# A change to a kernel

A Trainium2 kernel in Tile. Each change is traced through the code before it is run; then its result is given, and at the end why.

## The inputs

From the reference program:

~~~python
D_MODEL = 1024
BATCH = 1
SEQ = 256
DEPTH = 1
CONV_CH = 512
CONV_WIDTH = 31
N_HEADS = 8
N_KV_HEADS = 2
HEAD_DIM = 64
WINDOW = 128
ATTN_BLOCK = 128
N_GROUPS = 4
EXPERTS_PER_GROUP = 8
N_EXPERTS = N_GROUPS * EXPERTS_PER_GROUP
EXPERT_TOP_K = 2
D_FF_EXPERT = 512
MOE_BLOCK = 128
NORM_EPS = 1e-6
Q_DIM = N_HEADS * HEAD_DIM
KV_DIM = N_KV_HEADS * HEAD_DIM
IN_COLS = 2 * CONV_CH + Q_DIM + 2 * KV_DIM + 2 * D_MODEL
GRID_W = 64
CTX_LEN = 256
EPS = 1e-6
AXIS_ROPE_DIM = HEAD_DIM // 2
ROPE_THETA = 10000.0
Q_BLOCK = 128
HY_DIM = D_MODEL // 2
HY_ORDER = 2
HY_SHORT = 3
HY_EMB_BANDS = 16
HY_EMB_DIM = 1 + 2 * HY_EMB_BANDS
HY_FFN = 64
HY_FAST_DECAY = 0.3
HY_SLOW_DECAY = 1.5
HY_TARGET = 1e-2
Q_DIM_2 = N_HEADS * HEAD_DIM
KV_DIM_2 = N_KV_HEADS * HEAD_DIM
HY_COLS = (HY_ORDER + 1) * HY_DIM
GATE_COLS = 2 * D_MODEL
IN_COLS_2 = Q_DIM_2 + 2 * KV_DIM_2 + HY_COLS + GATE_COLS
PEER_HEADS = 8
PEER_N_KEYS = 128
PEER_N_EXPERTS = PEER_N_KEYS * PEER_N_KEYS
PEER_DK = 256
def setup_inputs(seed=0):
    out = dict(first_inputs(seed))
    for name, value in second_inputs(seed + 1).items():
        if name != "x":
            out[name + "_2"] = value
    return out
def setup_inputs(seed=0):
    import zlib
    import numpy as np
    out = dict(_drawn_inputs(seed))
    spreads = {}
    factors = {'g_mix': 2.696,
     'ln_conv_b': 3.033,
     'sinks': 3.08,
     'b_group': 4.952,
     'b_expert': 3.096,
     'norm_mix_g_2': 5.067,
     'norm_ffn_g_2': 23.96,
     'q_norm_g_2': 23.706,
     'k_norm_g_2': 27.862,
     'hy_conv_b_2': 4.854,
     'hf_b1_2': 5.451,
     'hf_b2_2': 5.047,
     'hf_b3_2': 3.728,
     'hf_freq_2': 8.0,
     'final_norm_g_2': 7.849,
     'b_dw': 3.029,
     'ln_conv_g': 4.182}
    for name, (base, spread) in spreads.items():
        noise = np.random.default_rng([zlib.crc32(name.encode()), seed]).standard_normal(out[name].shape)
        drawn = base * np.exp(spread * noise) if base else spread * noise
        out[name] = __import__('jax').numpy.asarray(drawn.astype(out[name].dtype))
    for name, factor in factors.items():
        out[name] = (out[name] * factor).astype(out[name].dtype)
    return out
~~~

## The kernel

This version passes the check below. Parts that the changes do not touch are left out, as marked.

~~~python
import math
from contextlib import ExitStack
import numpy as np
import concourse.bass as bass
import concourse.tile as tile
from concourse import mybir
F32 = mybir.dt.float32
F32R = mybir.dt.float32r
BF = mybir.dt.bfloat16
I32 = mybir.dt.int32
U32 = mybir.dt.uint32
AF = mybir.ActivationFunctionType
OP = mybir.AluOpType
AX = mybir.AxisListType
PSUM = bass.MemoryType.PSUM
DRAM = bass.MemoryType.DRAM
D = 1024
S = 256
# ... lines 19 to 32 left out
class K:
# ... lines 34 to 37 left out
    def __init__(self, tc, A, out, dbg=None):
        self.tc, self.nc, self.A, self.out, self.dbg = tc, tc.nc, A, out, dbg or {}
        self.n = 0
    def T(self, pool, shape, dt=F32, tag=None, bufs=None):
        self.n += 1
        nm = f"{tag or 't'}_{self.n}"
        kw = {"bufs": bufs} if bufs else {}
        return pool.tile(list(shape), dt, name=nm, tag=tag or nm, **kw)
    def ps(self, dt=F32):
        return self.T(self.pp, [128, 512], dt, "ps")
    def wload(self, src, shape, eng=None):
# ... lines 49 to 54 stand in the diff
        n = 1
        for s in shape:
            n *= s
        v = t[:, :n]
        if len(shape) == 2:
            v = v.rearrange("p (a b) -> p a b", a=shape[0])
        (eng or self.nc.sync).dma_start(v, src)
        return v
    def wsplit(self, w, o=None):
        shp = list(w.shape)
        if o:
            hi, lo = o
        else:
            hi = self.T(self.hp, shp, F32R, "hi")
            lo = self.T(self.hp, shp, F32R, "lo")
        ins = self.nc.scalar.activation(hi, w, AF.Copy)
        self.last_split = self.nc.vector.tensor_tensor(lo, w, hi.bitcast(F32), op=OP.subtract)
        if self.holds:
            h = self.holds.pop(0)
            if h:
                self.after(ins, h[0])
                self.after(self.last_split, h[1])
        return hi, lo
    def after(self, ins, prev):
        self.tc.add_manual_dep(ins.ins, prev.ins.name, mybir.DependencyInfo(
            mybir.DependencyClass.NoSync, mybir.DependencyReason.DATA), reason="issue order")
    def behind(self, ins, n=12):
        for q in reversed(self.nc.cur_bb.bb.instructions):
            if q is not ins.ins and q.engine == ins.ins.engine:
# ... lines 84 to 88 left out
    def split(self, pool, src, tag, bufs=None):
        shp = list(src.shape)
        hi = self.T(pool, shp, F32R, tag + "h", bufs)
        lo = self.T(pool, shp, F32R, tag + "l", bufs)
        self.nc.scalar.activation(hi, src, AF.Copy)
        self.nc.vector.tensor_tensor(lo, src, hi.bitcast(F32), op=OP.subtract)
        return hi, lo
    def mm3(self, ps, ah, al, bh, bl, first, last):
        mm = self.nc.tensor.matmul
        ins = mm(ps, ah, bh, start=first, stop=False)
        if self.pe_hold:
            self.after(ins, self.pe_hold)
            self.pe_hold = None
        mm(ps, ah, bl, start=False, stop=False)
        mm(ps, al, bh, start=False, stop=last)
    def rsqrt(self, pool, src, scale, shape, eps=EPS, tag=None):
        nc = self.nc
        v = self.T(pool, shape, F32, (tag or "rsq") + "v", 2)
        y = self.T(pool, shape, F32, (tag or "rsq") + "y", 2)
        nc.vector.tensor_scalar(v, src, scale, eps, op0=OP.mult, op1=OP.add)
        m = self.mhalf
        n = 1
        for s in shape[1:]:
            n *= s
        m = m[:, :n]
        if len(shape) == 3:
            m = m.rearrange("p (a b) -> p a b", a=shape[1])
# ... lines 116 to 137 left out
    def build(self):
        tc, nc, A = self.tc, self.nc, self.A
        with ExitStack() as es:
            keep = es.enter_context(tc.tile_pool(name="keep", bufs=1))
            self.keep = keep
            self.wA = es.enter_context(tc.tile_pool(name="wA", bufs=4))
            self.hp = es.enter_context(tc.tile_pool(name="hp", bufs=3))
# ... lines 145 to 151 left out
            def pool(st, name, bufs=1):
                return st.enter_context(tc.tile_pool(name=name, bufs=bufs, reuse_waits="tile"))
# ... lines 154 to 209 left out
    def xT(self, pool, x3, rstd, sc, bi, tag, xr=None, f=None, both=False, x32=None, early=(0,), behind=None):
# ... lines 211 to 218 left out
        if both:
            hl = self.T(pool, [128, 8, 2, S], F32R, tag)
            hi, lo = hl[:, :, 0], hl[:, :, 1]
        else:
            hi = self.T(pool, [128, 8, S], F32R, tag + "h")
            lo = self.T(pool, [128, 8, S], F32R, tag + "l")
# ... lines 225 to 232 left out
        holds = [(ia, iv) if e else None for e in early]
        pairs = []
        for k in range(8):
            a, p = k % 2, pv[k % 4][:, k // 4, :]
            if bi:
# ... lines 238 to 247 left out
                if a:
                    iv = nc.vector.tensor_tensor(lo[:, k - 1:k + 1, :], f, hi[:, k - 1:k + 1, :].bitcast(F32),
                                                 op=OP.subtract)
            else:
                ia = nc.scalar.activation(hi[:, k, :], p, AF.Copy, scale=sc(k))
                iv = nc.vector.scalar_tensor_tensor(lo[:, k, :], p, sc(k), hi[:, k, :].bitcast(F32),
# ... lines 254 to 256 left out
        self.holds = holds + [pairs[q] for q in self.HQ]
# ... lines 258 to 278 left out
    def col_tile(self, src, xh, xl, nk=8):
# ... lines 280 to 283 left out
        wh, wl = self.wsplit(w)
# ... lines 285 to 296 left out
    def ada(self):
        nc, A, keep, l1 = self.nc, self.A, self.keep, self.l1
# ... lines 299 to 302 left out
        nc.scalar.activation(th, cc, AF.Tanh, scale=0.5)
# ... lines 304 to 342 left out
    def ada_vec(self, lo, hi, n, parts=(), i0=0):
# ... lines 344 to 354 left out
        nc.scalar.activation(th, self.scb, AF.Tanh, scale=0.5)
        nc.vector.scalar_tensor_tensor(self.scb, th, 1.0, self.scb, op0=OP.add, op1=OP.mult)
    def ada2(self):
        nc, m = self.nc, self.modT
        for s in range(32):
            w = self.wload(self.A["adat"][s], [1024])
            ins = nc.vector.scalar_tensor_tensor(w, w, 0.5, self.scb, op0=OP.mult, op1=OP.mult,
                                                 accum_out=m[:, 16 + s, 0:1])
# ... lines 363 to 376 left out
    def mix1(self):
        nc, m1, A = self.nc, self.m1, self.A
        ws = A["ws1"]
        wi = [0]
# ... lines 381 to 386 left out
        x32 = self.T(m1, [128, 8, S], F32, "x32")
        xh, xl = self.xT(m1, self.h, rstd, lambda k: self.cv("g_mix", k), None, "x", x32=x32, early=(1,))
# ... lines 389 to 392 left out
        acc = self.T(m1, [128, 4, S], F32, "acc")
# ... lines 394 to 396 left out
        def conv():
            for j, i in [(j, 2 * i2 + a) for i2 in range(2) for j in range(31) for a in range(2)]:
# ... lines 399 to 404 left out
                else:
                    ins = nc.vector.scalar_tensor_tensor(acc[:, i, :], vt[:, i, j:j + S], self.cv("w_dw", o),
# ... lines 407 to 434 left out
        wh, wl = self.wsplit(w)
# ... lines 436 to 444 left out
        for j in range(16):
            src = nxt().rearrange("p (k c) -> p k c", k=8)
# ... lines 447 to 465 left out
        for _ in lg:
            pass
        for jj in range(4):
            wc = self.wsplit(self.wload(nxt(), [1024]))
# ... lines 470 to 481 left out
    def proj(self, w, a, xh, xl):
        p = self.ps()[:, :S]
        wh = w[0].rearrange("p (k c) -> p k c", k=4)
        wl = w[1].rearrange("p (k c) -> p k c", k=4)
# ... lines 486 to 499 left out
    def tokmajor_out(self, nxt, mh, ml, fin, more):
        def part(w, kk, t, p):
            wh, wl = w
# ... lines 503 to 519 left out
    def conv_ln(self, acc):
# ... lines 521 to 526 left out
        ps = self.ps()[:, :S]
# ... lines 528 to 530 left out
        nc.scalar.activation(mu, ps, AF.Copy, scale=1.0 / 512)
        d = acc
        nc.vector.tensor_tensor(d, acc, mu[:, None, :].to_broadcast([128, 4, S]), op=OP.subtract)
        sq = self.T(m1, [128, 4, S], F32, "xxr")
# ... lines 535 to 564 left out
    def attn1(self, qT, kT, v):
        nc, m1, A = self.nc, self.m1, self.A
# ... lines 567 to 571 left out
        for n in range(2):
# ... lines 573 to 601 left out
            for h in range(8):
                nc.scalar.activation(sc[:, h, :nk], sc[:, h, :nk], AF.Exp, bias=nm[:, h:h + 1],
                                     accum_out=sm[:, h:h + 1])
# ... lines 605 to 636 left out
    def moe(self):
        nc, me, A = self.nc, self.me, self.A
# ... lines 639 to 655 left out
        L = self.T(me, [128, 2, 36], F32, "L")
# ... lines 657 to 660 left out
        xh = self.T(me, [128, 2, D], F32R, "xnh")
        xl = self.T(me, [128, 2, D], F32R, "xnl")
# ... lines 663 to 668 left out
        def v(shape, dt=F32):
            return self.T(me, [128] + shape, dt)
        tt, ts = nc.vector.tensor_tensor, nc.vector.tensor_scalar
        G = L[:, :, 0:4]
        gm, gs, pg, gx = v([2]), v([2]), v([2]), v([2])
        gd, ge, gq = v([2, 4]), v([2, 4]), v([2, 4])
        nc.vector.tensor_reduce(gm, G, axis=AX.X, op=OP.max)
        tt(gd, G, gm[:, :, None].to_broadcast([128, 2, 4]), op=OP.subtract)
        nc.scalar.activation(ge, gd, AF.Exp)
        nc.vector.tensor_reduce(gs, ge, axis=AX.X, op=OP.add)
        nc.vector.reciprocal(pg, gs)
        ts(gq, gd, 0.0, None, op0=OP.is_ge)
        tt(gq, gq, self.rev4[:, None, :].to_broadcast([128, 2, 4]), op=OP.mult)
        nc.vector.tensor_reduce(gx, gq, axis=AX.X, op=OP.max)
# ... lines 683 to 697 left out
        ts(gs, w1, 1.0, None, op0=OP.add)
# ... lines 699 to 708 left out
        tt(W, W, W2, op=OP.add)
        tt(M, M, M2, op=OP.add)
# ... lines 711 to 725 left out
        nc.vector.tensor_reduce(cmax, cnt, axis=AX.X, op=OP.max)
# ... lines 727 to 734 left out
        def experts(lo, hi, pre=None):
# ... lines 736 to 770 left out
        self.wi = 0
        self.wpools = pools + self.early
        self.wrap = pools
        experts(0, 28)
        for _ in bg:
            pass
        pools = self.wpools
        self.wi = 0
        pre = [self.up_load(*gu(28), kq) for kq in range(4)]
        self.wpools = pools[-3:]
        self.overflow(many, wg, wu, wd)
        self.wpools, self.wi = pools, 8
# ... lines 783 to 787 left out
    def overflow(self, many, wg, wu, wd):
        nc, me = self.nc, self.me
        tt, ts, stt = nc.vector.tensor_tensor, nc.vector.tensor_scalar, nc.vector.scalar_tensor_tensor
# ... lines 791 to 833 left out
    def gather(self, R4, W4):
        nc, me = self.nc, self.me
        tt = nc.vector.tensor_tensor
        n = R4.shape[2]
        sh = [128, 2, n, 64]
# ... lines 839 to 856 left out
    def selw(self, sw, i, n=2):
# ... lines 858 to 862 left out
        for o in range(2):
            for t in range(2):
                src = sw[:, t, i:i + 2, :] if o == 0 and n == 2 else s2[:, t]
# ... lines 866 to 869 left out
        nc.vector.tensor_reduce(w, p, axis=AX.X, op=OP.add)
# ... lines 871 to 924 left out
    def background(self):
        nc, A, l1, hp = self.nc, self.A, self.l2, self.hp
        bp = self.bp
        tt, ts, stt = nc.vector.tensor_tensor, nc.vector.tensor_scalar, nc.vector.scalar_tensor_tensor
# ... lines 929 to 931 left out
        for t in range(2):
            c = self.T(hp, [128, D], F32, "hi")
            nc.scalar.dma_start(c, A["ctx"][t * 128:(t + 1) * 128, :])
            sq = self.T(hp, [128, D], F32, "lo")
# ... lines 936 to 969 left out
        sq = self.T(bp, [128, 2, 128], F32, "sn", 1)
# ... lines 971 to 1014 left out
        for o in range(2):
# ... lines 1016 to 1020 left out
            w4 = self.T(hp, [64, 2, 512], F32, "hi")
# ... lines 1022 to 1044 left out
            for i in range(5):
                src = df if i in (2, 3) else sm
# ... lines 1047 to 1054 left out
    def mix2(self):
        nc, m2, A, h = self.nc, self.m2, self.A, self.h
        tt, ts, stt = nc.vector.tensor_tensor, nc.vector.tensor_scalar, nc.vector.scalar_tensor_tensor
        ws = A["ws2"]
        wi = [0]
# ... lines 1060 to 1067 left out
        for t in range(2):
# ... lines 1069 to 1079 left out
            last = nc.gpsimd.tensor_tensor(rs[:, o], v[:, o], self.mhalf[:, o], op=OP.pow)
        xh, xl = self.xT(m2o, h, rs, lambda k: self.ma[:, 0, k:k + 1], lambda k: self.modT[:, k, 0:1], "x", early=(1,))
# ... lines 1082 to 1092 left out
        for u in range(4):
            wh, wl = self.wsplit(self.wload(nxt().rearrange("p (k c) -> p k c", k=2), [2, 512]))
# ... lines 1095 to 1102 left out
        for u in range(2):
            wh, wl = self.wsplit(self.wload(nxt().rearrange("p (k c) -> p k c", k=4), [4, 256]))
# ... lines 1105 to 1158 left out
        for _ in ag:
# ... lines 1160 to 1168 left out
        for _ in hg:
            pass
        hh, hl = self.hy
        for jj in range(4):
            wh = self.wsplit(self.wload(nxt(), [1024]))
# ... lines 1174 to 1180 left out
        self.wpools = [(self.wA, "wA")]
        self.px = self.rpool("px")
# ... lines 1183 to 1193 left out
    def attn2(self, qk, rope):
        nc, m2 = self.nc, self.m2
        tt, ts, stt = nc.vector.tensor_tensor, nc.vector.tensor_scalar, nc.vector.scalar_tensor_tensor
# ... lines 1197 to 1201 left out
        for t in range(2):
            sq = self.T(m2, [128, 1024], F32, ("x1t", "x2T")[t])[:, :640]
# ... lines 1204 to 1209 left out
        for t in range(2):
# ... lines 1211 to 1214 left out
            rt = self.T(m2, [128, 1024], F32, ("x1t", "x2T")[t])[:, :640]
# ... lines 1216 to 1224 left out
        for _ in range(4):
# ... lines 1226 to 1239 left out
        def scores(n, j):
# ... lines 1241 to 1250 left out
            for s in range(2):
                nc.scalar.activation(P[:, s, :], pp[s], AF.Exp, scale=0.125, bias=mx[:, s:s + 1],
                                     accum_out=sm[:, s:s + 1])
# ... lines 1254 to 1265 left out
        def values(n, j, pT):
# ... lines 1267 to 1272 left out
            sl = slice(n * 128, (n + 1) * 128)
            nc.scalar.activation(ah[:, j, sl], po, AF.Copy)
            tt(al[:, j, sl], po, ah[:, j, sl].bitcast(F32), op=OP.subtract)
        units = [(n, j) for n in range(2) for j in range(4)]
        P, pT = {}, {}
        for i in range(len(units) + 3):
            if i > 2:
                values(*units[i - 3], pT.pop(i - 3))
            if 1 < i <= len(units) + 1:
                pT[i - 2] = turn(P.pop(i - 2))
# ... lines 1283 to 1286 left out
    def hyena(self, vt, x1t, x2T, FT, IV):
        nc, m2 = self.nc, self.m2
        tt = nc.vector.tensor_tensor
        src = vt
        for o in range(2):
            kf = self.kf[o]
            Y = self.T(self.m2o, [128, 4, 512], F32, "xxr")
            for i in range(2):
                U = []
                for f in (i, 2 + i):
                    p = self.ps()
                    for t in range(2):
                        nc.tensor.matmul(p, FT[:, t, f * 128:(f + 1) * 128], src[:, t, :], start=t == 0, stop=t == 1)
                    U.append(p)
# ... lines 1301 to 1305 left out
                tt(Y[:, i, :], Y[:, i, :], t1, op=OP.subtract)
# ... lines 1307 to 1311 left out
            if o == 0:
# ... lines 1313 to 1319 left out
                src = y1
            else:
                hh = self.T(m2, [128, 4, S], F32R, "hyh")
                hl = self.T(m2, [128, 4, S], F32R, "x1t")
                self.hy = hh, hl
                for c in range(4):
                    p = self.ps()[:, :S]
                    for f in range(4):
                        nc.tensor.matmul(p, Y[:, f, c * 128:(c + 1) * 128], IV[:, f, :], start=f == 0, stop=f == 3)
                    z = self.T(m2, [128, S], F32, "z", 3)
                    tt(z, p, x2T[:, c, :], op=OP.mult)
                    nc.scalar.activation(hh[:, c, :], z, AF.Copy)
                    tt(hl[:, c, :], z, hh[:, c, :].bitcast(F32), op=OP.subtract)
# ... lines 1333 to 1345 stand in the diff
        self.xm = self.xT(px, self.x2, self.rs2, lambda k: self.ma[:, 2, k:k + 1], lambda k: self.modT[:, 24 + k, 0:1],
                          "xm", xr=self.m2o, f=self.m2o, both=True, early=(0, 0, 1), behind=self.last_x2)
        self.x2d = self.T(self.dp, [S, D], F32, "x2d")
        self.nc.sync.dma_start(self.x2d.rearrange("(t p) d -> p t d", p=128), self.x2)
    def peer(self):
        nc, A = self.nc, self.A
        tt, ts, stt = nc.vector.tensor_tensor, nc.vector.tensor_scalar, nc.vector.scalar_tensor_tensor
        xm = self.xm
        xh, xl = xm[:, :, 0], xm[:, :, 1]
        N0, ND = self.NG, self.ND
        B = self.T(self.pb, [128, 128, ND], F32, "B")
        Bf = B.rearrange("p c s -> p (c s)")
        kt = []
        self.iotb = self.T(self.rt, [128, 640], BF, "iotb")
        nc.vector.tensor_copy(self.iotb[:, 0:128], self.iota)
        nc.vector.tensor_copy(self.iotb[:, 128:640].rearrange("p (e a) -> p e a", a=4),
                              self.iota[:, :, None].to_broadcast([128, 128, 4]))
        Sc = Bf[:, 128 * ND - 4096:].rearrange("p (m t n) -> p m t n", m=16, t=2)
        rg = self.routing([Bf[:, 128 * ND - 8192 + 2048 * t:128 * ND - 6144 + 2048 * t] for t in range(2)], Sc)
        late = None
        def score(m, q, kt):
            p = self.ps()[:, :S]
            for t in range(2):
                nc.tensor.matmul(p[:, t * 128:(t + 1) * 128], q[:, t * 128:(t + 1) * 128], kt, start=True, stop=True)
# ... lines 1370 to 1375 stand in the diff
            if m % 8 == 0:
                kt = self.wload(A["keysT"][:, m * 128:(m + 8) * 128].rearrange("p (m n) -> p m n", m=8), [8, 128])
            if m in first:
                p = first[m]
            else:
                p = self.col_tile(A["wq"][m].rearrange("p (k c) -> p k c", k=8), xh, xl)
            q = self.T(self.rt, [128, S], F32, "qp", 2)
            nc.scalar.activation(q, p, AF.Copy)
# ... lines 1384 to 1452 stand in the diff
            for t in range(2):
                for a in range(2):
                    nc.tensor.transpose(p[:, t, a * 128:(a + 1) * 128], oT[b // 2][:, 2 * b % 4 + a, t * 128:(t + 1) * 128],
                                        self.ident)
            d = slice(b * 256, (b + 1) * 256)
            tt(x2[:, :, d], x2[:, :, d], p, op=OP.add)
        def squares(b):
            d = slice(b * 256, (b + 1) * 256)
            for t in range(2):
                nc.scalar.activation(sq[:, :S], x2[:, t, d], AF.Square, accum_out=ss[:, t, b:b + 1])
            e = nc.vector if b == 3 else nc.gpsimd
            e.tensor_tensor(x2[:, :, d], x2[:, :, d], gn[:, None, d].to_broadcast([128, 2, S]), op=OP.mult)
# ... lines 1465 to 1480 stand in the diff
                rows(k // 2 - 1)
        squares(2)
        rows(3)
        squares(3)
        s2 = self.T(self.rt, [128, 2], F32, "r7")
        nc.vector.tensor_reduce(s2, ss, axis=AX.X, op=OP.add)
        rs = self.rsqrt(self.rt, s2, 1.0 / D, [128, 2])
        for t in range(2):
# ... lines 1489 to 1564 stand in the diff
        NC = self.NC
        x2s = self.T(self.px, [128, 2 * D], F32, "x2")
        off = [0]
        def carve(n):
            off[0] += n
            return x2s[:, off[0] - n:off[0]]
        def heads(x):
            return x.rearrange("p (h j) -> p h j", h=8)
        names = {n: heads(carve(128)) for n in ("rv0", "rv1", "ri0", "ri1", "pu", "pf", "ra", "rb", "rc")}
# ... lines 1574 to 1597 stand in the diff
            half = halves[t].bitcast(BF).rearrange("p (h x) -> p h x", h=16)
            for i in range(2):
                nc.vector.tensor_copy(ix[i], iu[i])
            o = 0
            for a in range(8):
                n = self.NB[a]
                tt(cand[:, :, o:o + n], v[1][:, :, 0:n], v[0][:, :, a:a + 1].to_broadcast([128, 8, n]), op=OP.add)
                o += n
                if a % 4 == 3:
                    yield
            tt(cand[:, :, o:o + 8], v[0][:, :, 8:16], v[1][:, :, 0:1].to_broadcast([128, 8, 8]), op=OP.add)
            best = names["rv0"]
            pu = names["pu"].bitcast(U32)
            for hd in range(8):
                s = cand[:, hd, :]
                for r in range(2):
                    o = slice(8 * r, 8 * r + 8)
                    nc.vector.max(best[:, hd, o], s)
                    nc.vector.max_index(pu[:, hd, o], best[:, hd, o], s)
                    if r == 0:
                        nc.vector.match_replace(s, best[:, hd, o], s, -3.0e38)
                if hd % 2:
# ... lines 1620 to 1622 left out
            st = [sum(self.NB[:i]) for i in range(9)]
            ts(fa, p, float(st[1]), None, op0=OP.is_ge)
            for i in range(2, 8):
                stt(fa, p, float(st[i]), fa, op0=OP.is_ge, op1=OP.add)
            yield
            ts(fb, p, float(st[8] - 1), 0.0, op0=OP.subtract, op1=OP.max)
            tt(bf["a"], fa, fb, op=OP.add)
            ts(fb, p, float(st[1]), float(self.NB[0] // self.NB[1]), op0=OP.is_ge, op1=OP.mult)
            for i in range(2, 9):
                stt(fb, p, float(st[i]), fb, op0=OP.is_ge, op1=OP.add)
                if i < 8 and self.NB[i] != self.NB[i - 1]:
                    ts(fb, fb, float(self.NB[i - 1] // self.NB[i]), None, op0=OP.mult)
                if i == 4:
                    yield
            stt(fc, fb, -float(self.NB[7]), p, op0=OP.mult, op1=OP.add)
            ts(fb, p, float(st[8]), 0.0, op0=OP.subtract, op1=OP.max)
            tt(bf["b"], fc, fb, op=OP.subtract)
            yield
            for i, (rk, e) in enumerate((("a", "e0"), ("b", "e1"))):
                oh = half[:, 8 * i:8 * i + 8, :].rearrange("p h (j a) -> p h j a", j=16)
                for q in range(2):
                    h = slice(4 * q, 4 * q + 4)
                    sh = [128, 4, 16, 16]
                    tt(oh[:, h], i16.to_broadcast(sh), bf[rk][:, h, :, None].to_broadcast(sh), op=OP.is_equal)
                    yield
                tt(oh, oh, ix[i][:, :, None, :].to_broadcast([128, 8, 16, 16]), op=OP.mult)
# ... lines 1649 to 1654 left out
            tt(best, best, b0[:, :, None].to_broadcast([128, 8, 16]), op=OP.subtract)
            nc.scalar.activation(best, best, AF.Exp)
            nc.vector.tensor_reduce(b0, best, axis=AX.X, op=OP.add)
            nc.vector.reciprocal(b0, b0)
            tt(best, best, b0[:, :, None].to_broadcast([128, 8, 16]), op=OP.mult)
# ... lines 1660 to 1673 left out
    def gbuild(self, B):
        nc = self.nc
        tt = nc.vector.tensor_tensor
        gx = self.T(self.px, [128, 2 * D], F32, "x2")
# ... lines 1678 to 1681 left out
        sh = [128, 2, 128, 4]
# ... lines 1683 to 1709 left out
def _f(a):
    return np.ascontiguousarray(a, dtype=np.float32)
# ... lines 1712 to 1715 left out
def _consts():
# ... lines 1717 to 1721 left out
    lo, hi = math.log(1e-2) / 1.5, math.log(1e-2) / 0.3
# ... lines 1723 to 1753 left out
def _prep(I):
    P = {}
# ... lines 1756 to 1761 left out
    q = w[:, 1024:1536].reshape(D, 2, 4, 64)
    for j in range(4):
        tiles.append(_col(q[:, :, j, :].reshape(D, 128), 8))
    for o in range(1536, 3840, 128):
        tiles.append(_col(w[:, o:o + 128], 8))
    wc, wa = I["w_conv_out"][0], I["w_attn_out"][0]
    wa = wa.reshape(2, 4, 64, D).transpose(1, 0, 2, 3).reshape(512, D)
    for w in (wa, wc):
        for jj in range(4):
            tiles.append(_col(w[:, jj * 256:(jj + 1) * 256], 4))
    def rows(w):
        return [_col(w[kk * 256:(kk + 1) * 256, c * 512:(c + 1) * 512], 2) for c in range(2) for kk in range(4)]
    tiles += rows(I["w_out"][0])
    P["ws1"] = _f(np.stack(tiles))
    cv = np.zeros((128, NCV), np.float32)
    def put(name, a):
        o, n = _CV[name]
        assert a.shape[1] == n, (name, a.shape)
        cv[:a.shape[0], o:o + n] = a
    put("g_mix", _vec(I["g_mix"][0]))
    put("b_dw", _vec(I["b_dw"][0]))
    put("w_dw", I["w_dw"][0, :, 0, :].reshape(31, 4, 128).transpose(2, 1, 0).reshape(128, 124))
    put("ln_g", _vec(I["ln_conv_g"][0]))
    put("ln_b", _vec(I["ln_conv_b"][0]))
    put("g_ffn", I["g_ffn"][0].reshape(128, 8))
    put("norm_mix", _vec(I["norm_mix_g_2"][0]))
    put("norm_ffn", _vec(I["norm_ffn_g_2"][0]))
    put("hcw", I["hy_conv_w_2"][0].reshape(3, 12, 128).transpose(2, 1, 0).reshape(128, 36))
# ... lines 1790 to 1793 left out
    put("cc", np.concatenate([_vec(I["c_2"][0]), _vec(I["c_ctx_2"])], 1))
    P["cvec"] = cv
    P["rvec"] = _f(np.concatenate([I["sinks"][0], I["b_group"][0], I["b_expert"][0], I["q_norm_g_2"][0],
                                   I["k_norm_g_2"][0]])[None])
    P["ada"] = _f(np.stack([_col(I["ada_w_2"][0][kk * 256:(kk + 1) * 256, b * 512:(b + 1) * 512], 2)
                            for b in range(4) for kk in range(4)]))
    P["adat"] = _f(I["ada_w_2"][0][:, 2 * D:].T.reshape(32, 128, D))
    P["crow"] = _f(I["c_2"])
    P["iota"] = np.arange(128, dtype=np.float32)[None]
    P["tri"] = _f(np.triu(np.ones((128, 128)), 1))
    P["wr"] = _f(np.concatenate([I["w_group"][0], I["w_expert"][0]], 1).reshape(128, 8, 36))
    for n in ("w_gate", "w_up", "w_down"):
        P[n] = _f(I[n][0])
    P["ctx"] = _f(I["ctx_2"].reshape(S, D))
    w2 = I["w_in_2"][0]
    P["wkv2"] = _f(np.stack([_col(w2[:, 512:640], 8), _col(w2[:, 640:768], 8)]))
    z, F, FK, IV, dec = _consts()
    P["zT"], P["dftk"], P["decay"] = z, FK, dec
    hw = np.zeros((64, 192), np.float32)
    hw[:33, 0:64] = I["hf_w1_2"][0]
    hw[:, 64:128] = I["hf_w2_2"][0]
    hw[:, 128:192] = I["hf_w3_2"][0]
    P["hfw"] = hw
    P["hfw4"] = _f(I["hf_w4_2"][0])
    P["skip"] = _f(I["hy_skip_2"][0])
    P["dft"], P["idft"] = F, IV
    P["rope"] = _rope()
    wq = I["peer_wq_2"][0]
    P["wq"] = _f(np.stack([_col(wq[:, m * 128:(m + 1) * 128], 8) for m in range(16)]))
# ... lines 1823 to 1833 stand in the diff
    tiles = rows_k(q2, 2) + rows_k(w2[:, 512:768], 4)
    for o in range(768, 4352, 128):
        tiles.append(_col(w2[:, o:o + 128], 8))
    wa, wh = I["w_attn_out_2"][0], I["w_hy_out_2"][0]
    wa = wa.reshape(2, 4, 64, D).transpose(1, 0, 2, 3).reshape(512, D)
    for w in (wa, wh):
        for jj in range(4):
            tiles.append(_col(w[:, jj * 256:(jj + 1) * 256], 4))
    tiles += rows(I["w_out_2"][0])
    P["ws2"] = _f(np.stack(tiles))
    P["ident"] = np.eye(128, dtype=np.float32)
# ... lines 1845 to 1848 left out
    sl = np.array([2.0 ** (-(h + 1)) for h in range(8)], np.float32)
    P["alibi"] = _f(np.where(ok[:, None, :], -(sl[None, :, None] * rel[:, None, :].astype(np.float32)), NEG))
    return P
def kernel(**inputs):
# ... lines 1853 to 1856 left out
    args = {n: nc.dram_tensor(f"in_{n}_dram", list(a.shape), mybir.dt.from_np(a.dtype), kind="ExternalInput").ap()
            for n, a in arrays.items()}
    out = nc.dram_tensor("out_0_dram", [S, D], F32, kind="ExternalOutput").ap()
    with tile.TileContext(nc, schedule_with_timeline_sim=True) as tc:
        K(tc, args, out).build()
    r = _run(nc, [{f"in_{n}_dram": a for n, a in arrays.items()}], core_ids=[0])
    return np.asarray(r.results[0]["out_0_dram"]).reshape(1, S, D)
~~~

## The check

Each version is built for the chip and then run in the instruction-level simulator with its race detector on. The run must end, and the outputs must be finite and agree with the reference within bounds. A version can fail by a data race, a semaphore race, a deadlock, NaN or inf, wrong values, a read of memory that it has not written, or a refusal by the build. The simulator fills memory that was never written with NaN and refuses most reads of bytes that still belong to an earlier tile. Tile gives a tile its slot at its first write; tiles of one tag take their slots in the order in which the code first writes them, while other ready work may be reordered; a deadlock over slots is found when the kernel is built.

## Change 1, to the kernel above

~~~diff
--- before.py
+++ after.py
@@ -49,6 +49,12 @@
         pools = self.wpools
         p, tag = pools[self.wi % len(pools)]
         self.wi += 1
+        if p is None:
+            v = tag[:, :math.prod(shape)]
+            if len(shape) == 2:
+                v = v.rearrange("p (a b) -> p a b", a=shape[0])
+            (eng or self.nc.sync).dma_start(v, src)
+            return v
         if self.wrap and self.wi == len(pools):
             self.wpools, self.wrap, self.wi = self.wrap, None, 0
         t = self.T(p, [128, 1024], F32, tag)
@@ -1333,13 +1339,11 @@
                     yield
     NB = [16, 8, 8, 4, 4, 2, 2, 2] + [1] * 8
     NC = sum(NB)
-    C0 = 66
-    NG = 32
-    GG = 128 // NG
-    GJ = -(-128 // GG)
-    GP = GG * NG
-    GU = ()
-    GV = [c for c in range(125) if c % 7 < 4]
+    C0 = 40
+    NS, GN = 3, 32
+    GG = 128 // GN
+    GJ = 128 // GG
+    NG = NS * GN
     ND = S - NG
     def peer_in(self):
         px = self.px
@@ -1370,6 +1374,7 @@
             nc.scalar.activation(Sc[:, m], p.rearrange("p (t n) -> p t n", t=2), AF.Copy)
         first = dict(enumerate(self.col_group([A["wq"][m].rearrange("p (k c) -> p k c", k=8) for m in range(self.NF)],
                                               xh, xl)))
+        x32 = self.T(self.px, [128, 8, S], F32, "x32")
         for m in range(16):
             if m > 2:
                 next(rg, 0)
@@ -1384,69 +1389,76 @@
             if late:
                 score(*late)
             late = (m, q, kt[:, m % 8, :])
+            if m == 4:
+                tt(x32, xh.bitcast(F32), xl.bitcast(F32), op=OP.add)
         score(*late)
         for _ in range(3):
             next(rg)
-        self.expand(xh, xl)
+        self.expand(x32)
+        w4 = self.T(self.px, [128, 4, 1024], F32, "xm")
+        self.wpools = [(self.wA, "wA")] * 4 + [(self.hp, "hi")] * 3 + [(self.hp, "lo")] * 3
+        self.wpools += [(None, w4[:, i, :]) for i in range(4)]
+        self.wi = 0
         gb = ga = None
         tau = 0
+        self.sums = []
         def act(c, tau, p):
-            z = self.T(self.rt, [128, ND], F32, "qz", 2)
-            nc.scalar.activation(z, p[:, 1], AF.Copy)
-            tt(z, p[:, 0], z, op=OP.add)
             if tau < ND:
-                nc.scalar.activation(B[:, c, tau:], z[:, tau:], AF.Gelu_apprx_tanh)
+                nc.scalar.activation(B[:, c, tau:], p[:, tau:], AF.Gelu_apprx_tanh)
             if tau:
                 g = self.T(self.rt, [128, ND], F32, "qp", 2)
-                a = nc.scalar.activation(g[:, :tau], z[:, :tau], AF.Gelu_apprx_tanh)
-                self.last_up = a, tt(B[:, c, :tau], B[:, c, :tau], g[:, :tau], op=OP.mult)
+                nc.scalar.activation(g[:, :tau], p[:, :tau], AF.Gelu_apprx_tanh)
+                tt(B[:, c, :tau], B[:, c, :tau], g[:, :tau], op=OP.mult)
+        nj = self.NS * self.GJ
+        def gathers(n):
+            nonlocal ga
+            if ga is None:
+                if not self.picked:
+                    return
+                ga = self.gathered()
+                self.g0, self.gn = n, 0
+            while self.gn < (n - self.g0) * nj // (252 - self.g0):
+                next(ga, 0)
+                self.gn += 1
         for c in range(128):
             if c < self.C0:
-                if c % 3 < 2:
+                for _ in range(2 if c < 12 else 1):
                     next(rg, 0)
             else:
                 if c == self.C0:
                     for _ in rg:
                         pass
                     gb = self.gbuild(B)
-                    ga = self.gathered()
                 want = (c - self.C0 + 1) * ND // (128 - self.C0)
                 while tau < want:
                     gb(tau // 4, c)
                     tau += 4
-                if c in self.GU:
-                    next(ga, 0)
-            wh, wl = self.wsplit(self.wload(A["ut"][c].rearrange("p (k e) -> p k e", k=8), [8, 128]))
-            p = self.ps()[:, :2 * ND].rearrange("p (a t) -> p a t", a=2)
+            gathers(c)
+            w = self.wload(A["ut"][c].rearrange("p (k e) -> p k e", k=8), [8, 128])
+            p = self.ps()[:, :ND]
             for k in range(8):
-                nc.tensor.matmul(p, wh[:, k, :], xm[:, k, :, N0:], start=k == 0, stop=False)
-                nc.tensor.matmul(p[:, 0], wl[:, k, :], xm[:, k, 0, N0:], start=False, stop=k == 7)
+                nc.tensor.matmul(p, w[:, k, :], x32[:, k, N0:], start=k == 0, stop=k == 7)
             act(c, tau, p)
         self.x2 = x2 = self.T(self.px, [128, 2, D], F32, "x2")
         nc.sync.dma_start(x2, self.x2d.rearrange("(t p) d -> p t d", p=128))
-        acc = [self.ps().rearrange("p (a t) -> p a t", a=2) for _ in range(8)]
-        both = self.T(self.px, [128, 8, 2, S], F32R, "xm").rearrange("p k a t -> p (k a t)")
-        wb = both[:, :8 * ND].rearrange("p (c a t) -> p c a t", c=4, a=2)
-        def parts(c):
-            vh, vl = self.wsplit(self.wload(A["v"][c], [1024]))
-            w = wb[:, c % 4]
-            nc.scalar.activation(w[:, 0], B[:, c, :], AF.Copy)
-            tt(w[:, 1], B[:, c, :], w[:, 0].bitcast(F32), op=OP.subtract)
-            return vh, vl, w
-        def prod(c, k, vh, vl, w):
-            d = slice(k * 128, (k + 1) * 128)
-            nc.tensor.matmul(acc[k][:, :, N0:], vh[:, d], w, start=c == 0, stop=False)
-            nc.tensor.matmul(acc[k][:, 0, N0:], vl[:, d], w[:, 0], start=False, stop=c == 127)
+        acc = [self.ps()[:, :S] for _ in range(8)]
+        def prod(c, k, w):
+            nc.tensor.matmul(acc[k][:, N0:], w[:, k * 128:(k + 1) * 128], B[:, c, :], start=c == 0, stop=c == 127)
+        def summed(s, k):
+            nc.tensor.matmul(acc[k][:, s * self.GN:(s + 1) * self.GN], self.sums[s][:, k * 128:(k + 1) * 128], self.sel,
+                             start=False, stop=False)
+        ns = 0
         for c in range(126):
-            if c in self.GV and c > 2:
-                next(ga, 0)
-            self.holds = [self.last_up] * 8 if 0 < c < 4 else []
-            w = parts(c)
+            gathers(128 + c)
+            w = self.wload(A["v"][c], [1024])
             for k in range(8):
-                prod(c, k, *w)
-        last = [(c,) + parts(c) for c in range(126, 128)]
-        gn = self.T(self.wA, [128, 1024], F32, "wA")
-        nc.sync.dma_start(gn, A["fnorm"].to_broadcast([128, D]))
+                prod(c, k, w)
+            if c > 1 and ns < len(self.sums):
+                for k in range(8):
+                    summed(ns, k)
+                ns += 1
+        last = [(c, self.wload(A["v"][c], [1024])) for c in range(126, 128)]
+        gn = self.wload(A["fnorm"].to_broadcast([128, D]), [1024])
         ss = self.T(self.rt, [128, 2, 4], F32, "r6")
         def rows(b):
             p = self.ps().rearrange("p (t d) -> p t d", t=2)
@@ -1465,16 +1477,20 @@
         for _ in ga:
             pass
         g2 = self.modT[:, 40:48, 0]
-        sq = self.T(self.gp, [128, D], F32, "g")
-        oT = [self.T(self.gp, [128, D], F32, "g").rearrange("p (k t) -> p k t", k=4) for _ in range(2)]
+        sq = self.T(self.gp, [128, 2 * D], F32, "g")
+        oT = self.T(self.gp, [128, 2 * D], F32, "g").rearrange("p (i k t) -> p i k t", i=2, k=4)
+        oT = [oT[:, i] for i in range(2)]
         for k in range(8):
-            d = slice(k * 128, (k + 1) * 128)
             o = oT[k // 4][:, k % 4]
-            nc.tensor.matmul(acc[k][:, 1, 0:N0], self.xd[0:self.GP, d], self.sel[0:self.GP], start=False, stop=False)
             for w in last:
-                prod(w[0], k, *w[1:])
-            nc.scalar.activation(o, acc[k][:, 1], AF.Copy, scale=g2[:, k:k + 1])
-            stt(o[:, N0:], acc[k][:, 0, N0:], g2[:, k:k + 1], o[:, N0:], op0=OP.mult, op1=OP.add)
+                if w[0] == 127:
+                    for s in range(ns, self.NS):
+                        summed(s, k)
+                prod(w[0], k, w[1])
+            if k % 2:
+                nc.scalar.activation(o, acc[k], AF.Copy, scale=g2[:, k:k + 1])
+            else:
+                ts(o, acc[k], g2[:, k:k + 1], None, op0=OP.mult)
             if k > 1 and k % 2 == 0:
                 if k > 3:
                     squares(k // 2 - 2)
@@ -1489,76 +1505,73 @@
             nc.scalar.activation(x2[:, t, 0:512], x2[:, t, 0:512], AF.Copy, scale=rs[:, t:t + 1])
             ts(x2[:, t, 512:], x2[:, t, 512:], rs[:, t:t + 1], None, op0=OP.mult)
             nc.sync.dma_start(self.out[t * 128:(t + 1) * 128, :], x2[:, t, :])
-    def expand(self, xh, xl):
+    def expand(self, x32):
         nc = self.nc
-        P, G, n = self.GP, self.GG, self.NG
-        self.xd = self.T(self.rt, [128, D], F32, "xd")
-        w = self.T(self.gp, [128, D], F32, "g")[:, 0:8 * P].rearrange("p (k m) -> p k m", k=8)
-        sh = [128, 8, G, n]
-        nc.vector.tensor_tensor(w.rearrange("p k (g t) -> p k g t", g=G),
-                                xh[:, :, None, 0:n].bitcast(F32).to_broadcast(sh),
-                                xl[:, :, None, 0:n].bitcast(F32).to_broadcast(sh), op=OP.add)
-        for hf in range(2):
-            p = self.ps()
-            for kk in range(4):
-                nc.tensor.transpose(p[0:P, kk * 128:(kk + 1) * 128], w[:, 4 * hf + kk, :], self.ident)
-            nc.scalar.activation(self.xd[0:P, hf * 512:(hf + 1) * 512], p[0:P], AF.Copy)
+        n, G = self.GN, self.GG
+        self.picked = False
+        self.gx = [self.T(self.rt, [128, D], F32, "xd%d" % s) for s in range(self.NS)]
+        for s in range(self.NS):
+            w = self.T(self.gp, [128, 2 * D], F32, "g")[:, 0:D].rearrange("p (k g t) -> p k g t", k=8, g=G)
+            nc.gpsimd.tensor_copy(w, x32[:, :, None, s * n:(s + 1) * n].to_broadcast([128, 8, G, n]))
+            for hf in range(2):
+                p = self.ps()
+                for kk in range(4):
+                    nc.tensor.transpose(p[:, kk * 128:(kk + 1) * 128],
+                                        w[:, 4 * hf + kk].rearrange("p g t -> p (g t)"), self.ident)
+                nc.scalar.activation(self.gx[s][:, hf * 512:(hf + 1) * 512], p, AF.Copy)
     def picks(self, e0, e1, w):
         nc = self.nc
-        n, J = self.NG, self.GJ
-        t = self.T(self.gp, [128, D], F32, "g")
+        n, J = self.GN, self.GJ
+        t = self.T(self.gp, [128, 2 * D], F32, "g")
         f, wc, idi = t[:, 0:128], t[:, 128:256], t[:, 256:384].bitcast(I32)
-        self.gi = self.T(self.rt, [128, J], I32, "gi")
-        self.gw = self.T(self.rt, [128, J], F32, "gw")
-        self.ga = self.T(self.rt, [128, J], F32, "ga")
-        nc.vector.memset(self.gw, 0.0)
-        nc.vector.memset(self.ga, 0.0)
-        nc.vector.scalar_tensor_tensor(f[0:n], e1[0:n], 128.0, e0[0:n], op0=OP.mult, op1=OP.add)
-        nc.vector.tensor_copy(idi[0:n], f[0:n])
-        nc.vector.tensor_copy(wc[0:n], w[0:n])
-        for g in range(self.GG):
-            m = min(J, 128 - g * J)
-            for d, s in ((self.gi, idi), (self.gw, wc)):
-                nc.scalar.dma_start(d[g * n:(g + 1) * n, 0:m], s[0:n, g * J:g * J + m])
+        self.gi = self.T(self.rt, [128, self.NS, J], I32, "gi")
+        self.gw = self.T(self.rt, [128, self.NS, J], F32, "gw")
+        self.ga = self.T(self.rt, [128, self.NS, J], F32, "ga")
+        nc.vector.scalar_tensor_tensor(f, e1, 128.0, e0, op0=OP.mult, op1=OP.add)
+        nc.vector.tensor_copy(idi, f)
+        nc.vector.tensor_copy(wc, w)
+        for s in range(self.NS):
+            for d, q in ((self.gi, idi), (self.gw, wc)):
+                for g in range(self.GG):
+                    nc.scalar.dma_start(d[g * n:(g + 1) * n, s, :], q[s * n:(s + 1) * n, g * J:(g + 1) * J])
+        self.sel = self.T(self.rt, [128, n], F32, "gsel")
+        nc.scalar.dma_start(self.sel, self.A["sel"])
+        self.picked = True
     def gathered(self):
         nc, A = self.nc, self.A
-        tt, stt = nc.vector.tensor_tensor, nc.vector.scalar_tensor_tensor
-        n, J, P = self.NG, self.GJ, self.GP
-        todo = [(tab, j) for tab in ("u", "v") for j in range(J)]
-        buf = {}
-        def used(j):
-            return n * sum(g * J + j < 128 for g in range(self.GG))
-        def fetch():
-            if todo:
-                tab, j = todo.pop(0)
-                t = self.T(self.gp, [128, D], F32, "g")
-                buf[tab, j] = t
-                m = used(j)
-                nc.gpsimd.indirect_dma_start(out=t[0:m], out_offset=None,
-                                             in_=A[tab + "r"], in_offset=bass.IndirectOffsetOnAxis(ap=self.gi[0:m, j:j + 1], axis=0))
-        for _ in range(3):
-            fetch()
-        for j in range(J):
-            t, m = buf.pop(("u", j)), used(j)
-            self.after(stt(t[0:m], t[0:m], 1.0, self.xd[0:m], op0=OP.mult, op1=OP.mult,
-                           accum_out=self.ga[0:m, j:j + 1]), self.last_split)
-            fetch()
-            yield
-        nc.scalar.activation(self.ga[0:P], self.ga[0:P], AF.Gelu_apprx_tanh)
-        yield
-        tt(self.gw[0:P], self.gw[0:P], self.ga[0:P], op=OP.mult)
-        self.sel = self.T(self.rt, [128, n], F32, "gsel")
-        nc.scalar.dma_start(self.sel, A["sel"])
-        acc = self.xd
-        for j in range(J):
-            t, m = buf.pop(("v", j)), used(j)
+        stt = nc.vector.scalar_tensor_tensor
+        J, n = self.GJ, self.NS * self.GJ
+        buf, acc = {}, self.T(self.rt, [128, D], F32, "xa")
+        def fetch(i):
+            if i < n:
+                buf[i] = self.T(self.gp, [128, 2 * D], F32, "g")
+                nc.gpsimd.indirect_dma_start(out=buf[i], out_offset=None, in_=A["uv"], in_offset=bass.IndirectOffsetOnAxis(
+                    ap=self.gi[:, i // J, i % J:i % J + 1], axis=0))
+        def add(i):
+            nonlocal acc
+            s, j = i // J, i % J
+            t, a, w = buf.pop(i)[:, D:], self.ga[:, s, j:j + 1], self.gw[:, s, j:j + 1]
+            nc.vector.tensor_tensor(w, w, a, op=OP.mult)
             if j:
-                self.after(stt(acc[0:m], t[0:m], self.gw[0:m, j:j + 1], acc[0:m], op0=OP.mult, op1=OP.add),
-                           self.last_split)
+                stt(acc, t, w, acc, op0=OP.mult, op1=OP.add)
             else:
-                nc.vector.tensor_scalar(acc[0:P], t[0:P], self.gw[0:P, 0:1], None, op0=OP.mult)
-            fetch()
-            yield
+                if s:
+                    acc = self.gx[s - 1]
+                nc.vector.tensor_scalar(acc, t, w, None, op0=OP.mult)
+            if j == J - 1:
+                self.sums.append(acc)
+        for i in range(3):
+            fetch(i)
+        for i in range(n):
+            s, j = i // J, i % J
+            t, a = buf[i][:, 0:D], self.ga[:, s, j:j + 1]
+            stt(t, t, 1.0, self.gx[s], op0=OP.mult, op1=OP.mult, accum_out=a)
+            nc.scalar.activation(a, a, AF.Gelu_apprx_tanh)
+            if i:
+                add(i - 1)
+                fetch(i + 2)
+            yield
+        add(n - 1)
     def routing(self, halves, Sc):
         nc, rt = self.nc, self.rt
         tt, ts, stt = nc.vector.tensor_tensor, nc.vector.tensor_scalar, nc.vector.scalar_tensor_tensor
@@ -1574,24 +1587,31 @@
         bf = {n: heads(carve(64).bitcast(BF)) for n in ("x0", "x1", "a", "b", "e0", "e1")}
         cand = heads(carve(8 * NC))
         b0 = carve(8)
-        g = self.T(self.gp, [128, D], F32, "g")
+        g = self.T(self.gp, [128, 2 * D], F32, "g")
         keep = [(names["rv0"], names["rv1"], names["ri0"], names["ri1"]),
                 [heads(g[:, i * 128:(i + 1) * 128]) for i in range(4)]]
         self.lT = [self.T(rt, [128, 2, S], BF, "lTi"), self.T(rt, [128, S], F32, "lTw")]
         i16 = self.iotb[:, None, None, 0:16]
+        def scan(hd, t):
+            for i in range(2):
+                s = Sc[:, 2 * hd + i, t, :]
+                v, iu = keep[t][i][:, hd], keep[t][2 + i].bitcast(U32)[:, hd]
+                for r in range(2):
+                    o = slice(8 * r, 8 * r + 8)
+                    nc.vector.max(v[:, o], s)
+                    nc.vector.max_index(iu[:, o], v[:, o], s)
+                    if r == 0:
+                        nc.vector.match_replace(s, v[:, o], s, -3.0e38)
         for hd in range(8):
-            for t in range(2):
-                for i in range(2):
-                    s = Sc[:, 2 * hd + i, t, :]
-                    v, iu = keep[t][i][:, hd], keep[t][2 + i].bitcast(U32)[:, hd]
-                    for r in range(2):
-                        o = slice(8 * r, 8 * r + 8)
-                        nc.vector.max(v[:, o], s)
-                        nc.vector.max_index(iu[:, o], v[:, o], s)
-                        if r == 0:
-                            nc.vector.match_replace(s, v[:, o], s, -3.0e38)
-                yield
-        for t in range(2):
+            scan(hd, 0)
+            if hd < 5:
+                scan(hd, 1)
+            yield
+        for t in range(2):
+            if t:
+                for hd in range(5, 8):
+                    scan(hd, 1)
+                    yield
             v = keep[t][:2]
             iu = [x.bitcast(U32) for x in keep[t][2:]]
             ix = [bf["x%d" % i] for i in range(2)]
@@ -1823,11 +1843,9 @@
     P["keysT"] = _f(np.stack([I["peer_keys1_2"][0], I["peer_keys2_2"][0]], 1).transpose(3, 0, 1, 2).reshape(128, 2048))
     P["ut"] = _f(I["peer_u_2"][0].reshape(128, 128, 8, 128).transpose(1, 3, 2, 0).reshape(128, 128, 1024))
     P["v"] = _f(I["peer_v_2"][0].reshape(128, 128, D).transpose(1, 0, 2))
-    P["vr"] = P["v"].reshape(-1, D)
-    P["ur"] = _f(I["peer_u_2"][0].reshape(128, 128, D).transpose(1, 0, 2).reshape(-1, D))
-    sel = np.zeros((128, K.NG), np.float32)
-    sel[:K.GP] = np.tile(np.eye(K.NG, dtype=np.float32), (K.GG, 1))
-    P["sel"] = sel
+    P["uv"] = _f(np.concatenate([I["peer_u_2"][0].reshape(128, 128, D).transpose(1, 0, 2).reshape(-1, D),
+                                 P["v"].reshape(-1, D)], 1))
+    P["sel"] = np.tile(np.eye(K.GN, dtype=np.float32), (K.GG, 1))
     P["fnorm"] = _f(I["final_norm_g_2"][None])
     P["gfin"] = _f(I["g_final"][None])
     q2 = w2[:, 0:512].reshape(D, 2, 4, 64).transpose(0, 2, 1, 3).reshape(D, 512)
~~~

### Trace

1. The hunks in diff order.
- `wload`: a branch for `p is None` slices a given view.
- Constants: `C0` 40, `GN` 32, `NS` 3, `NG` 96, `ND` 160.
- `peer`: a new `x32` tile in `px`, filled at `m == 4`; `w4` under tag "xm" serves as four weight buffers; the loops over `c` use plain fp32 matmuls; `acc[k]` is one `[:, :S]` view per bank; `summed` adds the gathered part.
- Tail: `oT` is one "g" tile of 2*D.
- `expand`, `picks`, `gathered`: three groups of 32 tokens, and one table `uv`.
- `routing`: `scan(hd, t)`, with a yield per `hd` instead of per `(hd, t)`.
- `_prep`: `uv` and `sel`.

2. `wload` with `p is None`. Does the early return skip the wrap? In `wload`, `self.wrap` only matters where `wi == len(pools)`, and by `peer` it is `None` again: it is set in `moe` and reset there by `wload`. The pool list of 14 entries is indexed modulo 14, so entries 10 to 13 return `w4[:, i, :]`, 1024 wide. A later load into the same slice is a write after matmul reads of one tile, which Tile orders by its access history. `w4` takes tag "xm" only after the last readers of `xh` and `xl` (the column tiles and the add at `m == 4`). Closed.

3. `x32` and the up products. Does something write `x32` before its first read? `tt(x32, xh.bitcast(F32), xl.bitcast(F32), op=OP.add)` is written at `m == 4`, and `expand(x32)` follows the loop. The moving operand `x32[:, k, 96:]` has 160 columns and the output is `[:, :160]` of one bank, 640 bytes. Both operands are fp32 in SBUF. Legal, closed.

4. PSUM bits in `acc[k]`. `prod(0, k)` has `start=True` on columns 96 to 255. By the Trainium skill's PSUM page, this clears the bits of the whole 2 KiB bank on all four quadrants. `summed` with `start=False` then finds columns 0 to 95 clear and overwrites them. Each group s writes its own 32 columns once: 0-31, 32-63, 64-95. The guard `c > 1` places it after `prod(0, k)`; the remaining groups come just before `w[0] == 127`, after `for _ in ga: pass` has filled `sums`. Evacuation reads 256 written columns. Closed.

5. Gather indices. For s=1, g=2, token row 5: `gi[69, 1, :]` takes `idi[37, 64:96]`. `gx[1]` at partition 69 holds token 32+5=37, because `w` repeats the 32 tokens four times. `sel` row 69 has its one in column 5, so the sum lands in column 37. The `u` half `[:, 0:D]` and `v` half `[:, D:]` match the concatenation order. `ga` has no memset, but `accum_out` writes each column before Gelu reads it. Closed.

6. Accumulator reuse. At s=1, `acc = self.gx[0]`, first written by `add(32)` at i=33; the last dot that reads `gx[0]` is i=31. At s=2, `gx[1]` is written by `add(64)` at i=65, last dot at i=63. `sums` holds `xa`, `gx[0]`, `gx[1]`: distinct memory. Closed.

7. "g" slots. `fetch(i + 2)` follows `add(i - 1)`, so three fetched tiles are outstanding; routing's own `g` is also live while t=1 runs. The buffer count of `gp` is left out. A fetch lacking a slot would hang on routing's DVE work, which does not depend on the gather. No cycle shows in the printed lines.

8. B layout. 128*160 = 20480 floats. `Sc` starts at 16384 (row 102), the halves at 12288 (row 76). At `c == 40` all of `rg` is drained, and `act` has then written rows 0 to 39 only. Closed.

9. The pace of `scan` against `score`. The loop reads `if m > 2: next(rg, 0)` first in the body, and later `if late: score(*late)` with `late = (m, ...)`. So at the head of iteration m, `Sc[:, 0]` to `Sc[:, m-2]` are written. `scan(hd, t)` reads `Sc[:, 2*hd + i, t, :]`, so it needs rows 2hd and 2hd+1.

10. The old generator yielded after each `(hd, t)`: m=3 took hd 0 t 0, m=4 hd 0 t 1, m=5 hd 1 t 0, needing rows 2 and 3 with rows 0 to 3 written. It used 13 + 3 = 16 steps for 16 scan yields, always late enough.

11. The new generator yields once per hd. By hand:
- m=3: `scan(0, 0)`, `scan(0, 1)` read rows 0 and 1; rows 0 and 1 are written.
- m=4: `scan(1, 0)` reads rows 2 and 3; only rows 0 to 2 are written, since `score(3)` comes later in this same iteration.
- m=5: hd 2 reads rows 4 and 5; rows 0 to 3 are written.
- m=10: hd 7 reads rows 14 and 15; rows 0 to 8 are written.
Does an unchanged condition slow the pace? The lines `if m > 2:` and `next(rg, 0)` are diff context, and the next line is `if m % 8 == 0:`. Nothing skips alternate m.

12. Could another write fill these bytes first? `Sc` is a view of `B`; before the loop `B` has no printed writer other than `score` and `scan`'s own in-place `match_replace`, which follows the `max` of the same row, and `act` comes after. Tile orders by program order, so the `max` on `Sc[:, 3, 0]` at m=4 has no producer and the later `score` write becomes a write after that read. Scheduling cannot supply the data. `nc.vector.max` reads bytes never written, or bytes of a tile that held that space before.

13. Weighed: the slot count and the space total cannot be formed from the printed lines and show no fault. The routing scan outruns its scores on every schedule, from m=4 on. The forecast is a read of unwritten `Sc` rows, met before any wrong routing values can reach the output.

Verdict before the run: it reads memory that it has not written, or goes out of bounds (chance of passing: 4 in 100).

### Result

The version read memory that it had not written, or went out of bounds.

~~~text
RuntimeError: Attempt to read data for sbuf tensor B_1895_8965 (id: 1353) accessed memory that's potentially conflicting with
  - g1b_1672_7730 (line 45, 
~~~

## Trying a fix

Step 11 found it: tensor `B_1895_8965` holds the view `Sc`, and `scan(1, 0)` at m=4 reads row 3 before `score` writes it. Those bytes still belong to an earlier `g1b_1672_7730`. The message's line 45 is cut off, apparently describing that earlier tile; it gives no further owner.

~~~diff
--- before.py
+++ after.py
@@ -1377,5 +1377,5 @@
         x32 = self.T(self.px, [128, 8, S], F32, "x32")
         for m in range(16):
-            if m > 2:
+            if m > 2 and m % 2:
                 next(rg, 0)
             if m % 8 == 0:
~~~

Head hd now runs at m = 2hd + 3, when rows through 2hd + 1 are written, for hd 0 to 6. Head 7 follows the final score, within the three later steps. The generator is still drained at `C0`, before `gbuild`. No tile is added. Picks start later, which could expose a slot or gather fault that this read hid, but the printed order and bounds hold. Chance of passing: 80 in 100.

The patched version passed the check.

The run confirms the pace for the build and simulator; the patched version was not run on a chip. It cures the fault and keeps the merged scans: heads 0 to 6 run at m = 2*hd + 3, each exactly when its rows exist. It gives up six of the thirteen routing steps inside the loop. `if m > 8:` would also keep the reads behind the scores. That picks start later rests on left-out lines.

## Why change 1 failed

The deciding rule is that Tile takes dependencies in program order: a read that the code writes before its producer has no wait on that producer. The old loop met it by yielding after every `(hd, t)`, two steps per head against two new `Sc` rows. The message supplies the check of stale bytes. A chip would be harmed too: the top-16 search would take stale bytes as scores (not run).

The trace in hindsight. The forecast before the first run was right, by the real cause. Steps 9 and 11 decided it, and both hold. Step 12 left two outcomes open, bytes never written and bytes of an earlier tile; the message shows the second. Step 7 rested on the left-out buffer count of `gp`. The pass of the patched version, which keeps the same tiles, settles that doubt and the space doubt of step 13 for the build and simulator.

To carry over. When a change moves or merges `yield` lines in a generator that is stepped inside a producer loop, recount for each step which rows the producer has already issued. Count a producer that runs one iteration late, like `late`, as one row fewer: here the old pace already left the `t` 0 scans inside the loop no spare step.
